# A change to a kernel

A Trainium2 kernel in Tile. Each change is traced through the code before it is run; then its result is given, and at the end why.

## The inputs

From the reference program:

~~~python
D_MODEL = 2048
BATCH = 1
SEQ = 512
DEPTH = 2
DEC_BATCH = 8
DEC_SEQ = 16
PAST_LEN = 256
CHUNK = 64
N_A = DEPTH // 2
N_B = DEPTH - N_A
EXPAND_A = 2
E_A = EXPAND_A * D_MODEL
POOL_WINDOWS = (2, 4, 8, 16)
N_POOL_GROUPS = len(POOL_WINDOWS)
G_A = E_A // N_POOL_GROUPS
POOL_PAD = max(POOL_WINDOWS) - 1
N_HEADS = 16
HEAD_DIM = D_MODEL // N_HEADS
W_B = N_HEADS * HEAD_DIM
Q_BLOCK = 128
EPS = 1e-6
F_BIAS_MEAN = 3.0
kernel_name = 'yoco_pool_fox_streaming_step'
_drawn_inputs = setup_inputs
def setup_inputs(seed: int = 0) -> dict:
    key = jax.random.key(seed)
    ks = jax.random.split(key, 20)
    f32 = jnp.float32
    nrm = lambda k, s: jax.random.normal(k, s, f32)
    return {
        'x_prompt': nrm(ks[0], (BATCH, SEQ, D_MODEL)),
        'x_sample': nrm(ks[1], (DEC_BATCH, DEC_SEQ, D_MODEL)),
        'cache_k': nrm(ks[2], (DEC_BATCH, PAST_LEN, N_HEADS, HEAD_DIM)),
        'cache_v': nrm(ks[3], (DEC_BATCH, PAST_LEN, N_HEADS, HEAD_DIM)),
        'cache_logf': jax.nn.log_sigmoid(F_BIAS_MEAN + nrm(ks[4], (DEC_BATCH, PAST_LEN, N_HEADS))),
        'state_pool': nrm(ks[5], (N_A, DEC_BATCH, POOL_PAD, E_A)),
        'norm_a': 1.0 + 0.02 * nrm(ks[6], (N_A, D_MODEL)),
        'w_in_a': nrm(ks[7], (N_A, D_MODEL, 2 * E_A)) * D_MODEL ** -0.5,
        'w_grp_a': nrm(ks[8], (N_A, N_POOL_GROUPS, G_A, G_A)) * G_A ** -0.5,
        'scale_a': 1.0 + 0.02 * nrm(ks[9], (N_A, E_A)),
        'w_out_a': nrm(ks[10], (N_A, E_A, D_MODEL)) * E_A ** -0.5,
        'norm_kv': 1.0 + 0.02 * nrm(ks[11], (D_MODEL,)),
        'w_kv': nrm(ks[12], (D_MODEL, 2 * W_B + N_HEADS)) * D_MODEL ** -0.5,
        'b_f': F_BIAS_MEAN + 0.1 * nrm(ks[13], (N_HEADS,)),
        'norm_b': 1.0 + 0.02 * nrm(ks[14], (N_B, D_MODEL)),
        'w_in_b': nrm(ks[15], (N_B, D_MODEL, 2 * W_B)) * D_MODEL ** -0.5,
        'w_out_b': nrm(ks[16], (N_B, W_B, D_MODEL)) * W_B ** -0.5,
        'norm_f': 1.0 + 0.02 * nrm(ks[17], (D_MODEL,)),
    }
def setup_inputs(seed=0):
    import zlib
    import numpy as np
    out = dict(_drawn_inputs(seed))
    spreads = {}
    factors = {'cache_logf': 8.6,
     'norm_a': 2.772,
     'scale_a': 5.918,
     'norm_kv': 2.903,
     'norm_b': 8.0,
     'norm_f': 7.971}
    for name, (base, spread) in spreads.items():
        noise = np.random.default_rng([zlib.crc32(name.encode()), seed]).standard_normal(out[name].shape)
        drawn = base * np.exp(spread * noise) if base else spread * noise
        out[name] = __import__('jax').numpy.asarray(drawn.astype(out[name].dtype))
    for name, factor in factors.items():
        out[name] = (out[name] * factor).astype(out[name].dtype)
    return out
~~~

## The kernel

This version passes the check below. Parts that the changes do not touch are left out, as marked.

~~~python
import numpy as np
from contextlib import ExitStack
import concourse.bass as bass
import concourse.tile as tile
from concourse import mybir
from concourse._compat import with_exitstack
from concourse.masks import make_identity
F32 = mybir.dt.float32
F32R = mybir.dt.float32r
AF = mybir.ActivationFunctionType
ALU = mybir.AluOpType
AX = mybir.AxisListType
PSUM = bass.MemoryType.PSUM
DRAM = bass.MemoryType.DRAM
P = 128
D = 2048
KT = D // P
NP = 512
NB = 8
NI = 16
NS = NB * NI
NT = NP + NS
TT = NT // P
HALF = NT // 2
E_A = 4096
G_A = 1024
PAST = 256
H = 16
PAD = 15
EPS = 1e-6
NEG = -1.0e30
SEG = PAD + NI
UW = PAD + NP + NB * SEG
@with_exitstack
def tile_yoco_step(ctx, tc, i, o):
    nc = tc.nc
# ... lines 37 to 44 stand in the diff
                                channel_multiplier=cm)
    def newton_rsqrt(pool, v, r, shape, tag):
        a = pool.tile(shape, F32, tag=tag, name=tag)
        nc.scalar.activation(a, v, AF.Sqrt)
        nc.vector.reciprocal(r, a)
        nc.vector.tensor_tensor(a, r, r, op=ALU.mult)
        nc.vector.tensor_tensor(a, a, v, op=ALU.mult)
        nc.vector.tensor_scalar(a, a, -0.5, 1.5, op0=ALU.mult, op1=ALU.add)
        nc.vector.tensor_tensor(r, r, a, op=ALU.mult)
    ident = const.tile([P, P], F32, name="ident")
    make_identity(nc, ident)
    inv = const.tile([P, 16], F32, name="inv")
    for t in range(16):
# ... lines 58 to 83 stand in the diff
            try:
                next(work[0])
                return
            except StopIteration:
                work.pop(0)
    def make_ones(pool, tag):
        t = pool.tile([P, P], F32, tag=tag, name="ones")
        nc.vector.memset(t, 1.0)
# ... lines 92 to 101 stand in the diff
            src, scale = loads.pop(0)
            raw = wp.tile([P, 512], F32, tag="raw", name="raw", bufs=4)
            dma(raw.rearrange("p (k n) -> p k n", n=src.shape[-1]), src)
            raws.append([raw, scale])
    def scale_next(n):
        if len(raws) > n and raws[n][1] is not None:
            r = raws[n][0].rearrange("p (k n) -> p k n", n=P)
            nc.vector.tensor_tensor(r, r, raws[n][1].unsqueeze(2).to_broadcast([P, 4, P]), op=ALU.mult)
            raws[n][1] = None
    def split_next():
        if raws:
            scale_next(0)
            hi = wp.tile([P, 512], F32R, tag="whi", name="whi", bufs=3)
            lo = wp.tile([P, 512], F32R, tag="wlo", name="wlo", bufs=3)
            raw = raws.pop(0)[0]
            nc.scalar.activation(hi, raw, AF.Copy)
            scale_next(0)
            nc.vector.tensor_tensor(lo, raw, hi.bitcast(F32), op=ALU.subtract)
            parts.append((hi, lo))
    def prime():
        for _ in range(4):
            fetch()
        split_next()
        fetch()
        split_next()
        fetch()
    def chunk():
        split_next()
        fetch()
        return parts.pop(0)
    def proj(also=None):
        pp = ps.tile([P, 2, 512], F32, tag="mm", name="mmb", bufs=2)
        for c in range(4):
            wh, wl = (w.rearrange("p (k n) -> p k n", n=P) for w in chunk())
            for k in range(4):
                kk = 4 * c + k
                mm3(pp, wh[:, k, :], wl[:, k, :], xh[:, kk, :], xl[:, kk, :], kk == 0, kk == KT - 1)
                if kk % 2:
                    if also is not None and kk > 1:
                        next(also, None)
# ... lines 142 to 152 stand in the diff
    for h in range(H):
        queue(wkv, h * P, nkv_c)
        queue(wkv, D + h * P, nkv_c)
        if 0 < h < H - 1:
            queue(winb, D + (h - 1) * P, nb_c)
        queue(winb, h * P, nb_c)
    for h in (H - 2, H - 1):
# ... lines 160 to 442 stand in the diff
        scC = dram.tile([P, PAST], F32, name="scC")
        scN = dram.tile([H, NS], F32, name="scN")
        def rows_of(dst, t):
            for j in range(4):
                js = slice(32 * j, 32 * j + 32)
                store(dst[:, js].rearrange("(i r) c -> r i c", r=32), t[js])
        def key_rows(h, kt):
            kn = pb.tile([P, NT // 32, 32], F32, tag="kn", name="kn")
            nc.vector.transpose(kn.rearrange("p i c -> p (i c)"), kt)
            rows_of(o["k_prompt"][0, :, h, :], kn[:, : NP // 32])
            yield
            rows_of(o["k_sample"][:, :, h, :].rearrange("b s d -> (b s) d"), kn[:, NP // 32 :])
        def k_block(h, pp=None):
            if pp is None:
                pp = proj()
            kt = pb.tile([P, NT], F32, tag="kt", name="kt", bufs=2)
            nc.vector.tensor_tensor(halves(kt), pp[:, :, :HALF], halves(R), op=ALU.mult)
            kh = pb.tile([P, NP], F32R, tag="kh", name="kh")
            kl = pb.tile([P, NP], F32R, tag="kl", name="kl")
            split(kh, kl, kt[:, :NP])
            return kt, kh, kl
        def v_block(h, kt):
            pp = proj(key_rows(h, kt))
            vt = pb.tile([P, NT], F32, tag="vt", name="vt")
# ... lines 467 to 483 left out
        def forget(pi, wr):
            bf = pi.tile([P, H], F32, name="bf")
            dma(bf, i["b_f"].partition_broadcast(P))
            ones = make_ones(pi, "ones")
# ... lines 488 to 525 left out
            pl = ps.tile([P, 2, 512], F32, tag="mm", name="pl", bufs=2)
# ... lines 527 to 644 left out
        def attn(h, kt, kh, kl, v, q_, fk, kc, vc):
# ... lines 646 to 695 left out
            pr = [pk2.tile([P, (t + 1) * P], F32, tag=f"p{t}", name="pr") for t in range(4)]
# ... lines 697 to 730 left out
            pt3 = pk2.tile([P, P], F32, tag="p0", name="pt3")
# ... lines 732 to 744 left out
            po = psb.tile([P, 512], F32, tag="s", name="po", bufs=2)
# ... lines 746 to 767 left out
        with tc.tile_pool(name="pi", bufs=1) as pi:
# ... lines 769 to 782 left out
        pk2 = ctx2.enter_context(tc.tile_pool(name="pk2", bufs=1))
        og = big.tile([P, H, NT], F32, tag="acc", name="og")
# ... lines 785 to 801 left out
    oh = big.tile([P, H, NT], F32R, tag="xh", name="oh")
    ol = big.tile([P, H, NT], F32R, tag="xl", name="ol")
    yn = big.tile([P, TT, D], F32, tag="acc", name="yn")
    with tc.tile_pool(name="pc", bufs=1) as pc, tc.tile_pool(name="psc", bufs=1, space=PSUM) as psc:
        nf = pc.tile([P, D], F32, name="nf")
        dma(nf, i["norm_f"].partition_broadcast(P))
        ssq = pc.tile([P, TT, 4], F32, name="ssq")
        def mmx(out, t, wh, wl, k, first, last, passes=(0, 1, 2)):
            ts = slice(t * P, (t + 1) * P)
# ... lines 811 to 813 left out
        def rows_done(out, t, n):
            y = yn[:, t, n * 512 : (n + 1) * 512]
            nc.vector.tensor_tensor(y, out, y, op=ALU.add)
            junk = pc.tile([P, 512], F32, tag="junk", name="junk", bufs=2)
            nc.scalar.activation(junk, y, AF.Square, accum_out=ssq[:, t, n : n + 1])
            nc.vector.tensor_tensor(y, y, nf[:, n * 512 : (n + 1) * 512], op=ALU.mult)
        def sum_rows(t):
            pre = pc.tile([P, 1], F32, tag="pre", name="pre", bufs=2)
            nc.vector.tensor_reduce(pre, ssq[:, t, :3], axis=AX.X, op=ALU.add)
            nc.vector.tensor_scalar(pre, pre, 1.0 / D, EPS, op0=ALU.mult, op1=ALU.add)
            return pre
        def finish_rows(t, pre):
            last = ssq[:, t, 3:]
            a, v, r = (pc.tile([P, 1], F32, tag=g, name=g, bufs=2) for g in ("a", "v", "r"))
            nc.scalar.activation(a, last, AF.Sqrt, scale=1.0 / D, bias=pre)
            nc.vector.scalar_tensor_tensor(v, last, 1.0 / D, pre, op0=ALU.mult, op1=ALU.add)
            nc.vector.reciprocal(r, a)
            nc.vector.scalar_tensor_tensor(a, r, r, v, op0=ALU.mult, op1=ALU.mult)
            nc.vector.tensor_scalar(a, a, -0.5, 1.5, op0=ALU.mult, op1=ALU.add)
            nc.vector.tensor_tensor(r, r, a, op=ALU.mult)
            dst = o["y_prompt"][0][t * P : (t + 1) * P, :] if t < 4 else o["y_sample"].rearrange("b s d -> (b s) d")
            for q, (c0, c1) in enumerate(((0,512),(512,1024),(1024,2048))):
                y = yn[:, t, c0:c1]
                if q % 2:
                    nc.scalar.activation(y, y, AF.Copy, scale=r)
                else:
                    nc.vector.tensor_scalar_mul(y, y, r)
                store(dst[:, c0:c1], y)
        def load_stream(n):
            xt = pc.tile([P, TT, 512], F32, tag="fh", name="xt")
# ... lines 844 to 850 stand in the diff
            cs = slice(n * 512, (n + 1) * 512)
            u = [ps.tile([P, 2, 512], F32, tag="mm", name="mmf", bufs=2) for _ in range(2)]
            f = psc.tile([P, 512], F32, tag="f", name="f", bufs=2)
            outs = [u[0][:, 0, :], u[0][:, 1, :], u[1][:, 0, :], u[1][:, 1, :], f]
            if n < 3:
                ws = []
                if n == 0:
                    for q in range(4):
                        load_stream(q)
                for k in range(H):
                    if n == 0:
                        split(oh[:, k, :], ol[:, k, :], og[:, k, :])
                        wh, wl = (w.unsqueeze(1) for w in chunk())
                    else:
                        wh, wl = wchunk(woutb[:, k, cs].unsqueeze(1), 1, 512)
                    if k < H - 2:
                        for passes in ((0,), (1,), (2,)) if n + k == 0 else ((0, 1, 2),):
                            for t in range(TT):
                                mmx(outs[t], t, wh[:, 0], wl[:, 0], k, k == 0, False, passes)
                    else:
                        ws.append((wh, wl, k))
                for t in range(TT):
                    for wh, wl, k in ws:
                        mmx(outs[t], t, wh[:, 0], wl[:, 0], k, False, k == H - 1)
                    rows_done(outs[t], t, n)
            else:
                fh = pc.tile([P, H, 512], F32R, tag="fh", name="fh")
                fl = pc.tile([P, H, 512], F32R, tag="fl", name="fl")
                for k in range(H):
                    raw = wp.tile([P, 1, 512], F32, tag="raw", name="raw", bufs=4)
# ... lines 881 to 903 left out
    for name, shape in _OUTS:
# ... lines 905 to 909 left out
~~~

## The check

Each version is built for the chip and then run in the instruction-level simulator with its race detector on. The run must end, and the outputs must be finite and agree with the reference within bounds. A version can fail by a data race, a semaphore race, a deadlock, NaN or inf, wrong values, a read of memory that it has not written, or a refusal by the build. The simulator fills memory that was never written with NaN and refuses most reads of bytes that still belong to an earlier tile. Tile gives a tile its slot at its first write; tiles of one tag take their slots in the order in which the code first writes them, while other ready work may be reordered; a deadlock over slots is found when the kernel is built.

## Change 1, to the kernel above

~~~diff
--- before.py
+++ after.py
@@ -37,8 +37,6 @@
     dma = nc.sync.dma_start
     store = nc.sync.dma_start
     const = ctx.enter_context(tc.tile_pool(name="const", bufs=1))
-    big = ctx.enter_context(tc.tile_pool(name="big", bufs=1))
-    wp = ctx.enter_context(tc.tile_pool(name="wp", bufs=1))
     dram = ctx.enter_context(tc.tile_pool(name="dram", bufs=1, space=DRAM))
     def csel(t, view, pattern, op, fill, base, cm):
         nc.gpsimd.affine_select(out=view, in_=view, pattern=pattern, compare_op=op, fill=fill, base=base,
@@ -58,26 +56,11 @@
         nc.vector.memset(inv[:, t : t + 1], 1.0 / (t + 1))
     cols = const.tile([P, 80], F32, name="cols")
     na_c, sc_c, nkv_c, nb_c = cols[:, 0:16], cols[:, 16:48], cols[:, 48:64], cols[:, 64:80]
-    R = const.tile([P, NT], F32, name="R")
-    ps = ctx.enter_context(tc.tile_pool(name="ps", bufs=1, space=PSUM))
     def split(hi, lo, x, pin=False):
         a = nc.scalar.activation(hi, x, AF.Copy)
         if pin:
             tc.keep_in_program_order(a)
         nc.vector.tensor_tensor(lo, x, hi.bitcast(F32), op=ALU.subtract)
-    def wchunk(src, nk, nn, scale=None, pin=False):
-        raw = wp.tile([P, nk, nn], F32, tag="raw", name="raw", bufs=4)
-        dma(raw, src)
-        if scale is not None:
-            nc.vector.tensor_tensor(raw, raw, scale.unsqueeze(2).to_broadcast([P, nk, nn]), op=ALU.mult)
-        hi = wp.tile([P, nk, nn], F32R, tag="whi", name="whi", bufs=3)
-        lo = wp.tile([P, nk, nn], F32R, tag="wlo", name="wlo", bufs=3)
-        split(hi, lo, raw, pin)
-        return hi, lo
-    def mm3(acc_, wh, wl, xh, xl, first, last):
-        for w, x, f, l in ((wh, xh, first, False), (wh, xl, False, False), (wl, xh, False, last)):
-            for s in range(2):
-                nc.tensor.matmul(acc_[:, s, :HALF], w, x[:, s * HALF : (s + 1) * HALF], start=f, stop=l)
     work = []
     def tick():
         while work:
@@ -92,10 +75,340 @@
         return t
     def halves(t):
         return t.rearrange("p (s n) -> p s n", s=2)
+    def transpose(out, x, n=P):
+        nc.tensor.transpose(out, x, ident[:n, :n])
+    win = i["w_in_a"][0].rearrange("(kt p) n -> p kt n", p=P)
+    wkv = i["w_kv"].rearrange("(kt p) n -> p kt n", p=P)
+    winb = i["w_in_b"][0].rearrange("(kt p) n -> p kt n", p=P)
+    woutb = i["w_out_b"][0].rearrange("(kt p) n -> p kt n", p=P)
+    wout = i["w_out_a"][0].rearrange("(kt p) n -> p kt n", p=P)
+    PROD = (("m1", 1, 1), ("m6", 6, 6), ("m5", 3, 4), ("m7", 2, 5), ("m2", 5, 3), ("m3", 7, 2), ("m4", 4, 7))
+    xquad = [dram.tile([4 * P, NT], F32, name=f"xacc{j}") for j in range(4)]
+    xacc = [xquad[j // 2][j % 2 * 2 * P : (j % 2 + 1) * 2 * P, :] for j in range(8)]
+    dscr = [dram.tile([2 * P, NT], F32, name=f"dscr{j}") for j in range(16)]
+    gscr = [dram.tile([2 * P, NT], F32, name=f"gscr{j}") for j in range(16)]
+    def pair_rows(t):
+        return t.rearrange("(k p) n -> p k n", p=P)
+    ordered = ctx.enter_context(ExitStack())
+    ordered.enter_context(tc.manual_schedule(engines={mybir.EngineType.PE}))
+    with ExitStack() as sa:
+        psa = sa.enter_context(tc.tile_pool(name="psa", bufs=1, space=PSUM))
+        xs = sa.enter_context(tc.tile_pool(name="xs", bufs=1))
+        wa = sa.enter_context(tc.tile_pool(name="wa", bufs=1))
+        def tbank():
+            return psa.tile([P, 512], F32, tag="t", name="tb")
+        def xtile(shape, dt, name):
+            return xs.tile(shape, dt, tag="xs", name=name, bufs=16)
+        loads, raws, parts = [], [], []
+        def fetch():
+            if loads:
+                w8 = wa.tile([P, 2, 8, P], F32, tag="w8", name="w8", bufs=3)
+                dma(w8.rearrange("p a (b s) n -> p (a b) (s n)", b=2)[:, :, : 2 * P], loads.pop(0))
+                raws.append(w8)
+        def prep():
+            if raws:
+                w8 = raws.pop(0)
+                nc.vector.tensor_tensor(w8[:, :, 2:4, :], w8[:, :, 1:5:3, :], w8[:, :, 0:1, :].to_broadcast([P, 2, 2, P]),
+                                        op=ALU.subtract)
+                nc.vector.tensor_tensor(w8[:, :, 6, :], w8[:, :, 3, :], w8[:, :, 1, :], op=ALU.add)
+                nc.vector.tensor_tensor(w8[:, :, 7, :], w8[:, :, 6, :], w8[:, :, 5, :], op=ALU.subtract)
+                wh = wa.tile([P, 2, 7, P], F32R, tag="wh", name="wh", bufs=2)
+                wl = wa.tile([P, 2, 7, P], F32R, tag="wl", name="wl", bufs=2)
+                split(wh, wl, w8[:, :, 1:, :])
+                parts.append((wh, wl))
+        def queue(src, nkt):
+            for s in range(nkt // 4):
+                loads.append(src[:, 4 * s : 4 * s + 4, :])
+        def pair(kps, hook=None):
+            pp = {m: psa.tile([P, 512], F32, tag=m, name=m)[:, :HALF] for m, _, _ in PROD}
+            for s in range(len(kps) // 2):
+                wh, wl = parts.pop(0)
+                prep()
+                fetch()
+                for kk in range(2):
+                    kp = 2 * s + kk
+                    h, l = kps[kp]
+                    for m, a, b in PROD:
+                        for q, (w, x) in enumerate(((wh, h), (wh, l), (wl, h))):
+                            nc.tensor.matmul(pp[m], w[:, kk, a - 1, :], x[:, b - 1, :], start=kp + q == 0,
+                                             stop=kp == len(kps) - 1 and q == 2)
+                    if hook is not None:
+                        hook(kp)
+                    tick()
+            return pp
+        def combine(pp, dst):
+            def put(name, x, p, op):
+                for out, c in dst(name):
+                    nc.vector.tensor_tensor(out, x[:, c], pp[p][:, c], op=op) if len(out.shape) == 2 else \
+                        nc.vector.tensor_tensor(out, x[:, c].rearrange("p (b s) -> p b s", s=NI),
+                                                pp[p][:, c].rearrange("p (b s) -> p b s", s=NI), op=op)
+            v, u, e = (cm_.tile([P, HALF], F32, tag=f"c{x}", name=f"c{x}") for x in "vue")
+            nc.scalar.activation(v, pp["m1"], AF.Copy)
+            nc.vector.tensor_tensor(u, v, pp["m6"], op=ALU.add)
+            nc.vector.tensor_tensor(e, u, pp["m5"], op=ALU.subtract)
+            put("c22", e, "m7", ALU.subtract)
+            nc.vector.tensor_tensor(u, u, pp["m7"], op=ALU.subtract)
+            put("c11", v, "m2", ALU.add)
+            put("c12", e, "m3", ALU.subtract)
+            put("c21", u, "m4", ALU.subtract)
+        WHERE = {"c22": 0, "c21": 1, "c12": 2, "c11": 3}
+        def into(x4):
+            return lambda name: [(x4[:, WHERE[name], :], slice(0, HALF))]
+        def x4tile(name="x4"):
+            return cm_.tile([P, 4, HALF], F32, tag="x4", name=name, bufs=2)
+        def tbuild(x4, t, eng=None):
+            eng = eng or nc.vector
+            h = xtile([P, 7, HALF], F32R, "xh")
+            l = xtile([P, 7, HALF], F32R, "xl")
+            eng.tensor_tensor(t[:, 0, :], x4[:, 0, :], x4[:, 1, :], op=ALU.subtract)
+            nc.scalar.activation(h[:, 0:3, :], x4[:, 1:4, :], AF.Copy)
+            eng.tensor_tensor(t[:, 1, :], x4[:, 2, :], x4[:, 0, :], op=ALU.add)
+            eng.tensor_tensor(t[:, 2, :], x4[:, 2, :], t[:, 0, :], op=ALU.add)
+            nc.vector.tensor_tensor(l[:, 0:3, :], x4[:, 1:4, :], h[:, 0:3, :].bitcast(F32), op=ALU.subtract)
+            eng.tensor_tensor(t[:, 3, :], t[:, 2, :], x4[:, 3, :], op=ALU.subtract)
+            nc.scalar.activation(h[:, 3:7, :], t, AF.Copy)
+            nc.vector.tensor_tensor(l[:, 3:7, :], t, h[:, 3:7, :].bitcast(F32), op=ALU.subtract)
+            return h, l
+        def u_cols(g, p):
+            c0 = g * G_A + p * 2 * P
+            return win[:, :, c0 : c0 + 2 * P]
+        def g_cols(g, p):
+            c0 = E_A + g * G_A + p * 2 * P
+            return win[:, :, c0 : c0 + 2 * P]
+        gp = [(g, p) for g in range(4) for p in range(4)]
+        units = [("u", *gp[0])]
+        for n in range(1, 16):
+            units += [("u", *gp[n]), ("g", *gp[n - 1])]
+        units += [("g", *gp[15])]
+        for kind, g, p in units:
+            queue((u_cols if kind == "u" else g_cols)(g, p), KT)
+        for g in range(4):
+            wg = i["w_grp_a"][0, g].rearrange("(kt p) n -> p kt n", p=P)
+            for p in range(4):
+                queue(wg[:, :, p * 2 * P : (p + 1) * 2 * P], 8)
+            for c in range(8):
+                queue(wout[:, g * 8 : g * 8 + 8, c * 2 * P : (c + 1) * 2 * P], 8)
+        kps = []
+        with tc.tile_pool(name="p0", bufs=1) as p0:
+            turned = ["m1", "m6", "m5", "m7", "m2", "m3", "m4"]
+            nbank = [0]
+            def bank(name):
+                nbank[0] += 1
+                return psa.tile([P, 4, P], F32, tag=turned[nbank[0] % 7], name=name)
+            def load_rows(names, c0):
+                rows = p0.tile([96, P], F32, tag="rows", name="rows")
+                r0 = 0
+                for nm in names:
+                    v = i[nm] if len(i[nm].shape) == 1 else i[nm][0]
+                    n = v.shape[0] // P
+                    dma(rows[r0 : r0 + n, :], v.rearrange("(r c) -> r c", c=P))
+                    r0 += n
+                pc = tbank()
+                transpose(pc[:, :r0], rows[:r0, :], r0)
+                nc.vector.tensor_copy(cols[:, c0 : c0 + r0], pc[:, :r0])
+            idle = p0.tile([P, P], F32, name="idle")
+            nc.vector.memset(idle, 0.0)
+            warm = bank("warm")
+            for _ in range(8):
+                nc.tensor.matmul(warm[:, 0, :], idle, idle, start=True, stop=True)
+            ssq = p0.tile([P, TT, 2], F32, name="ssq")
+            xt = []
+            for t in range(TT):
+                x = xtile([P, D], F32, "xt")
+                src = i["x_prompt"][0][t * P : (t + 1) * P, :] if t < 4 else i["x_sample"].rearrange("b s d -> (b s) d")
+                for q in range(2):
+                    dma(x[:, q * 1024 : (q + 1) * 1024], src[:, q * 1024 : (q + 1) * 1024])
+                xt.append(x)
+                if t == 0:
+                    load_rows(("norm_a",), 0)
+                    fetch()
+                if t == 2:
+                    fetch()
+            load_rows(("scale_a", "norm_kv", "norm_b"), 16)
+            x4s = [xtile([P, 4, HALF], F32, "x4") for _ in range(7)] + [p0.tile([P, 4, HALF], F32, name="x47")]
+            fetch()
+            for t in range(TT):
+                ts = slice(t * P, (t + 1) * P)
+                for q in range(2):
+                    junk = p0.tile([P, 1024], F32, tag="junk", name="junk")
+                    nc.scalar.activation(junk, xt[t][:, q * 1024 : (q + 1) * 1024], AF.Square, accum_out=ssq[:, t, q : q + 1])
+                v = p0.tile([P, 1], F32, tag="v", name="v", bufs=2)
+                nc.vector.tensor_reduce(v, ssq[:, t, :], axis=AX.X, op=ALU.add)
+                nc.vector.tensor_scalar(v, v, 1.0 / D, EPS, op0=ALU.mult, op1=ALU.add)
+                rs = p0.tile([P, 1], F32, tag="rs", name="rs", bufs=2)
+                newton_rsqrt(p0, v, rs, [P, 1], "nr")
+                st = xtile([P, KT, P], F32, "st")
+                for q in range(4):
+                    b = bank("tr")
+                    for j in range(4):
+                        transpose(b[:, j, :], xt[t][:, (4 * q + j) * P : (4 * q + j + 1) * P])
+                    nc.scalar.activation(st[:, 4 * q : 4 * q + 4, :], b, AF.Copy)
+                for j in range(8):
+                    store(pair_rows(xacc[j])[:, :, ts], st[:, 2 * j : 2 * j + 2, :])
+                nc.vector.tensor_scalar_mul(xt[t], xt[t], rs)
+                for q in range(4):
+                    b = bank("tn")
+                    for j in range(4):
+                        transpose(b[:, j, :], xt[t][:, (4 * q + j) * P : (4 * q + j + 1) * P])
+                    for j in range(2):
+                        ks = slice(4 * q + 2 * j, 4 * q + 2 * j + 2)
+                        nc.vector.tensor_tensor(x4s[2 * q + j].rearrange("p (k s) n -> p k (s n)", k=2)[:, :, ts],
+                                                b[:, 2 * j : 2 * j + 2, :],
+                                                na_c[:, ks].unsqueeze(2).to_broadcast([P, 2, P]), op=ALU.mult)
+                if t == 2:
+                    prep()
+            prep()
+            for j in range(8):
+                tt = p0.tile([P, 4, HALF], F32, tag="tt", name="tt")
+                kps.append(tbuild(x4s[j], tt, nc.gpsimd if j % 2 else None))
+        cm_ = sa.enter_context(tc.tile_pool(name="cm_", bufs=1, reuse_waits="tile"))
+        last = [None]
+        with tc.tile_pool(name="pu", bufs=1, reuse_waits="tile") as pu:
+            def u_pair(g, p):
+                c0 = g * G_A + p * 2 * P
+                w = 2 << g
+                if p == 0:
+                    last[0] = pu.tile([P, 8, PAD], F32, tag="pp", name="last")
+                lst = last[0]
+                st = pu.tile([NB * PAD, 2 * P], F32, tag="st", name="st")
+                dma(st, i["state_pool"][0].rearrange("b s e -> (b s) e")[:, c0 : c0 + 2 * P])
+                ubs = [pu.tile([P, UW], F32, tag="ub", name="ub", bufs=2) for _ in range(2)]
+                segs = [ub[:, PAD + NP :].rearrange("p (b s) -> p b s", s=SEG) for ub in ubs]
+                def states(kp):
+                    if kp == 6:
+                        pv = tbank()
+                        for b in range(2):
+                            transpose(pv[:, b * P : b * P + NB * PAD], st[:, b * P : (b + 1) * P], NB * PAD)
+                        for b in range(2):
+                            nc.gpsimd.memset(ubs[b][:, :PAD], 0.0)
+                            nc.scalar.activation(segs[b][:, :, :PAD],
+                                                 pv[:, b * P : b * P + NB * PAD].rearrange("p (b s) -> p b s", s=PAD), AF.Copy)
+                pp = pair(kps, states)
+                def dst(name):
+                    b = WHERE[name] // 2
+                    if WHERE[name] % 2 == 0:
+                        return [(ubs[b][:, PAD : PAD + HALF], slice(0, HALF))]
+                    return [(ubs[b][:, PAD + HALF : PAD + NP], slice(0, NP - HALF)),
+                            (segs[b][:, :, PAD:], slice(NP - HALF, HALF))]
+                combine(pp, dst)
+                uss = []
+                for b in range(2):
+                    ub, seg = ubs[b], segs[b]
+                    us = pu.tile([P, NB * PAD], F32, tag="us", name="us", bufs=2)
+                    uss.append(us)
+                    nc.scalar.activation(us.rearrange("p (b s) -> p b s", s=PAD), seg[:, :, NI:], AF.Copy)
+                    nc.scalar.activation(lst[:, 2 * p + b, :], ub[:, NP : NP + PAD], AF.Copy)
+                    cur, sh = ub, 1
+                    for lv in range(g + 1):
+                        nx = pu.tile([P, UW], F32, tag=f"s{lv % 2}", name="sw")
+                        e0 = 2 * sh - 1
+                        nc.gpsimd.tensor_tensor(nx[:, e0:], cur[:, e0:], cur[:, e0 - sh : UW - sh], op=ALU.add)
+                        cur, sh = nx, sh * 2
+                    dd = pu.tile([P, NT], F32, tag=f"s{(g + 1) % 2}", name="dd")
+                    nc.vector.tensor_tensor(dd[:, : w - 1], cur[:, PAD : PAD + w - 1], inv[:, : w - 1], op=ALU.mult)
+                    nc.vector.tensor_tensor(dd[:, : w - 1], dd[:, : w - 1], ub[:, PAD : PAD + w - 1], op=ALU.subtract)
+                    nc.vector.scalar_tensor_tensor(dd[:, w - 1 : NP], cur[:, PAD + w - 1 : PAD + NP], 1.0 / w,
+                                                   ub[:, PAD + w - 1 : PAD + NP], op0=ALU.mult, op1=ALU.subtract)
+                    cseg = cur[:, PAD + NP :].rearrange("p (b s) -> p b s", s=SEG)
+                    nc.vector.scalar_tensor_tensor(dd[:, NP:].rearrange("p (b s) -> p b s", s=NI), cseg[:, :, PAD:], 1.0 / w,
+                                                   seg[:, :, PAD:], op0=ALU.mult, op1=ALU.subtract)
+                    store(dscr[4 * g + p][b * P : (b + 1) * P, :], dd)
+                work.append(pool_rows(g, p, uss, lst))
+            def pool_rows(g, p, uss, lst):
+                c0 = g * G_A + p * 2 * P
+                yield
+                yield
+                for b in range(2):
+                    yield
+                    tq = tbank()
+                    transpose(tq[: NB * PAD, :P], uss[b])
+                    po = pu.tile([NB * PAD, P], F32, tag="po", name="po")
+                    nc.scalar.activation(po, tq[: NB * PAD, :P], AF.Copy)
+                    store(o["pool_sample"][0].rearrange("b s e -> (b s) e")[:, c0 + b * P : c0 + (b + 1) * P], po)
+                if p == 3:
+                    yield
+                    tq = tbank()
+                    transpose(tq[: 8 * PAD, :P], lst.rearrange("p n s -> p (n s)"))
+                    pq = pu.tile([8 * PAD, P], F32, tag="po", name="pq")
+                    nc.scalar.activation(pq, tq[: 8 * PAD, :P], AF.Copy)
+                    for n in range(8):
+                        e0 = g * G_A + n * P
+                        store(o["pool_prompt"][0, 0][:, e0 : e0 + P], pq[n * PAD : (n + 1) * PAD, :])
+            def gate_pair(g, p):
+                pp = pair(kps)
+                sg = x4tile("sg")
+                combine(pp, into(sg))
+                for b in range(2):
+                    v = sg[:, 2 * b : 2 * b + 2, :]
+                    nc.scalar.activation(v, v, AF.Silu)
+                store(pair_rows(gscr[4 * g + p]), sg.rearrange("p (k s) n -> p k (s n)", k=2))
+            for kind, g, p in units[:-1]:
+                (u_pair if kind == "u" else gate_pair)(g, p)
+            while work:
+                tick()
+        gate_pair(*units[-1][1:])
+        with tc.tile_pool(name="py", bufs=1, reuse_waits="tile") as py:
+            def ttile():
+                return py.tile([P, 4, HALF], F32, tag="tt", name="tt")
+            def load4(t, pool=None, name="x4"):
+                x4 = x4tile(name) if pool is None else pool.tile([P, 4, HALF], F32, tag="y4", name=name)
+                dma(x4.rearrange("p (k s) n -> p k (s n)", k=2), pair_rows(t))
+                return x4
+            def d_side(g, out):
+                for j in range(4):
+                    x4 = load4(dscr[4 * g + j], py, "dd4")
+                    yield
+                    out.append(tbuild(x4, ttile()))
+                    yield
+            def y_pair(g, p, dk, out):
+                sg = py.tile([P, 2, NT], F32, tag="sg", name="sg4")
+                dma(sg, pair_rows(gscr[4 * g + p]))
+                pp = pair(dk)
+                m4 = x4tile("m4")
+                combine(pp, into(m4))
+                for b in range(2):
+                    e = g * 8 + p * 2 + b
+                    v = m4[:, 2 * b : 2 * b + 2, :].rearrange("p s n -> p (s n)")
+                    nc.vector.scalar_tensor_tensor(v, v, sc_c[:, e : e + 1], sg[:, b, :], op0=ALU.mult, op1=ALU.mult)
+                out.append(tbuild(m4, ttile()))
+            def out_pair(g, c, mk):
+                pp = pair(mk)
+                x4 = x4tile("o4")
+                combine(pp, into(x4))
+                nc.gpsimd.dma_start(pair_rows(xacc[c]), x4.rearrange("p (k s) n -> p k (s n)", k=2), accum_op=ALU.add)
+            dk = []
+            for _ in d_side(0, dk):
+                pass
+            for g in range(4):
+                mk = []
+                for p in range(4):
+                    y_pair(g, p, dk, mk)
+                nd = []
+                if g < 3:
+                    work.append(d_side(g + 1, nd))
+                for c in range(8):
+                    out_pair(g, c, mk)
+                while work:
+                    tick()
+                dk = nd
+    big = ctx.enter_context(tc.tile_pool(name="big", bufs=1, reuse_waits="tile"))
+    wp = ctx.enter_context(tc.tile_pool(name="wp", bufs=1, reuse_waits="tile"))
+    ps = ctx.enter_context(tc.tile_pool(name="ps", bufs=1, space=PSUM, reuse_waits="tile"))
+    def wchunk(src, nk, nn, scale=None, pin=False):
+        raw = wp.tile([P, nk, nn], F32, tag="raw", name="raw", bufs=4)
+        dma(raw, src)
+        if scale is not None:
+            nc.vector.tensor_tensor(raw, raw, scale.unsqueeze(2).to_broadcast([P, nk, nn]), op=ALU.mult)
+        hi = wp.tile([P, nk, nn], F32R, tag="whi", name="whi", bufs=3)
+        lo = wp.tile([P, nk, nn], F32R, tag="wlo", name="wlo", bufs=3)
+        split(hi, lo, raw, pin)
+        return hi, lo
+    def mm3(acc_, wh, wl, xh, xl, first, last):
+        for w, x, f, l in ((wh, xh, first, False), (wh, xl, False, False), (wl, xh, False, last)):
+            for s in range(2):
+                nc.tensor.matmul(acc_[:, s, :HALF], w, x[:, s * HALF : (s + 1) * HALF], start=f, stop=l)
     def tbank():
         return ps.tile([P, 512], F32, tag="t", name="tb", bufs=2)
-    def transpose(out, x, n=P):
-        nc.tensor.transpose(out, x, ident[:n, :n])
     loads, raws, parts = [], [], []
     def fetch():
         if loads:
@@ -142,11 +455,6 @@
                     if also is None or kk != 3:
                         tick()
         return pp
-    win = i["w_in_a"][0].rearrange("(kt p) n -> p kt n", p=P)
-    wkv = i["w_kv"].rearrange("(kt p) n -> p kt n", p=P)
-    winb = i["w_in_b"][0].rearrange("(kt p) n -> p kt n", p=P)
-    woutb = i["w_out_b"][0].rearrange("(kt p) n -> p kt n", p=P)
-    wout = i["w_out_a"][0].rearrange("(kt p) n -> p kt n", p=P)
     def queue(src, c0, scale):
         for c in range(4):
             loads.append((src[:, 4 * c : 4 * c + 4, c0 : c0 + P], scale[:, 4 * c : 4 * c + 4]))
@@ -160,283 +468,41 @@
         queue(winb, D + h * P, nb_c)
     for k in range(H):
         loads.append((woutb[:, k, :512].unsqueeze(1), None))
+    R = big.tile([P, NT], F32, name="R")
     xh = big.tile([P, KT, NT], F32R, tag="xh", name="xh")
     xl = big.tile([P, KT, NT], F32R, tag="xl", name="xl")
     acc = big.tile([P, KT, NT], F32, tag="acc", name="acc")
-    ordered = ctx.enter_context(ExitStack())
-    ordered.enter_context(tc.manual_schedule(engines={mybir.EngineType.PE}))
-    with tc.tile_pool(name="pa", bufs=1) as pa, tc.tile_pool(name="psa", bufs=1, space=PSUM) as psa:
-        count = [0]
-        def psmm():
-            count[0] += 1
-            if count[0] % 3 == 0:
-                return psa.tile([P, 2, 512], F32, tag="mmx", name="mmx")
-            return ps.tile([P, 2, 512], F32, tag="mm", name="mm", bufs=2)
-        def load_rows(names, c0):
-            rows = pa.tile([96, P], F32, tag="s0", name="rows")
-            r0 = 0
-            for nm in names:
-                v = i[nm] if len(i[nm].shape) == 1 else i[nm][0]
-                n = v.shape[0] // P
-                dma(rows[r0 : r0 + n, :], v.rearrange("(r c) -> r c", c=P))
-                r0 += n
-            pc = tbank()
-            transpose(pc[:, :r0], rows[:r0, :], r0)
-            nc.vector.tensor_copy(cols[:, c0 : c0 + r0], pc[:, :r0])
-        xq = [pa.tile([P, 4, TT, 256], F32, tag=t, name="xq") for t in ("dh", "dl")]
-        ssq = pa.tile([P, TT, 2], F32, tag="mh", name="ssq", bufs=2)
-        idle = pa.tile([P, P], F32, tag="s1", name="idle")
-        nc.vector.memset(idle, 0.0)
-        warm = psa.tile([P, 2, 512], F32, tag="mmx", name="warm")
-        for _ in range(8):
-            nc.tensor.matmul(warm[:, 0, :P], idle, idle, start=True, stop=True)
-        def load_eighth(e):
-            x = xq[e // 4][:, e % 4]
-            cs = slice(e * 256, (e + 1) * 256)
-            if e == 0:
-                load_rows(("norm_a",), 0)
-            dma(x[:, 4, :], i["x_sample"].rearrange("b s d -> (b s) d")[:, cs])
-            dma(x[:, :4, :], i["x_prompt"][0].rearrange("(t p) d -> p t d", p=P)[:, :, cs])
-        def turn_eighth(e):
-            x = xq[e // 4][:, e % 4]
-            ks = slice(2 * e, 2 * e + 2)
-            tp = ps.tile([P, 2, P], F32, tag="t", name="tp", bufs=2)
-            for j in range(2):
-                transpose(tp[:, j, :], x[:, 4, j * P : (j + 1) * P])
-            xg = pa.tile([P, 2, P], F32, tag="tmp", name="xg")
-            nc.vector.tensor_tensor(xg, tp, na_c[:, ks].unsqueeze(2).to_broadcast([P, 2, P]), op=ALU.mult)
-            split(xh[:, ks, NP:], xl[:, ks, NP:], xg)
-            nc.scalar.activation(acc[:, ks, NP:], tp, AF.Copy)
-            yield
-            for j in range(2):
-                k = 2 * e + j
-                if j:
-                    tp = psa.tile([P, 512], F32, tag="mmx", name="tpx")
-                else:
-                    tp = tbank()
-                for t in range(4):
-                    transpose(tp[:, t * P : (t + 1) * P], x[:, t, j * P : (j + 1) * P])
-                nc.scalar.activation(xh[:, k, :NP], tp, AF.Copy, scale=na_c[:, k : k + 1])
-                nc.vector.scalar_tensor_tensor(xl[:, k, :NP], tp, na_c[:, k : k + 1], xh[:, k, :NP].bitcast(F32),
-                                               op0=ALU.mult, op1=ALU.subtract)
-                if j or e % 2:
-                    nc.vector.tensor_copy(acc[:, k, :NP], tp)
-                else:
-                    nc.scalar.activation(acc[:, k, :NP], tp, AF.Copy)
-                yield
-        def squares(q, t):
-            junk = pa.tile([P, 4, 256], F32, tag="sg", name="junk")
-            nc.scalar.activation(junk, xq[q][:, :, t, :], AF.Square, accum_out=ssq[:, t, q : q + 1])
-        def norm_rows():
-            ones = make_ones(pa, "s0")
-            v = pa.tile([P, TT], F32, tag="nv", name="v")
-            nc.vector.tensor_reduce(v, ssq, axis=AX.X, op=ALU.add)
-            nc.vector.tensor_scalar(v, v, 1.0 / D, EPS, op0=ALU.mult, op1=ALU.add)
-            rs = pa.tile([P, TT], F32, tag="s1", name="rs")
-            newton_rsqrt(pa, v, rs, [P, TT], "nr")
-            dg = pa.tile([P, TT, P], F32, tag="ub", name="dg")
-            nc.vector.tensor_tensor(dg, ident.unsqueeze(1).to_broadcast([P, TT, P]), rs.unsqueeze(2).to_broadcast([P, TT, P]),
-                                    op=ALU.mult)
-            pr = psa.tile([P, 2, 512], F32, tag="mmx", name="pr")
-            for t in range(TT):
-                nc.tensor.matmul(pr[:, t // 4, t % 4 * P : (t % 4 + 1) * P], ones, dg[:, t, :], start=True, stop=True)
-            nc.scalar.activation(R[:, :NP], pr[:, 0, :], AF.Copy)
-            nc.scalar.activation(R[:, NP:], pr[:, 1, :P], AF.Copy)
-        def gemm_pair(src, nkt, xs, before=None, hook=None):
-            pp = [psmm(), psmm()]
-            for c in range(nkt // 2):
-                if before is not None:
-                    before(c)
-                if hook is None or c == 0:
-                    nxt = wchunk(src[:, 2 * c : 2 * c + 2, :], 2, 2 * P)
-                wh, wl = nxt
-                if hook is not None and c + 1 < nkt // 2:
-                    nxt = wchunk(src[:, 2 * c + 2 : 2 * c + 4, :], 2, 2 * P, pin=c < 2)
-                for b in range(2):
-                    for k in range(2):
-                        kk = 2 * c + k
-                        xhi, xlo = xs(kk)
-                        mm3(pp[b], wh[:, k, b * P : (b + 1) * P], wl[:, k, b * P : (b + 1) * P], xhi, xlo, kk == 0,
-                            kk == nkt - 1)
-                        if hook is not None:
-                            hook(c, 2 * b + k)
-                    if hook is None:
-                        tick()
-            return pp
-        def xs(k):
-            return xh[:, k, :], xl[:, k, :]
-        def u_pair(g, p, last, before=None, hook=None):
-            c0 = g * G_A + p * 2 * P
-            w = 2 << g
-            st = pa.tile([NB * PAD, 2 * P], F32, tag="st", name="st")
-            dma(st, i["state_pool"][0].rearrange("b s e -> (b s) e")[:, c0 : c0 + 2 * P])
-            prev = [None]
-            def states(c):
-                if before is not None:
-                    before(c)
-                if c == 7:
-                    prev[0] = tbank()
-                    for b in range(2):
-                        transpose(prev[0][:, b * P : b * P + NB * PAD], st[:, b * P : (b + 1) * P], NB * PAD)
-            pp = gemm_pair(win[:, :, c0 : c0 + 2 * P], KT, xs, states, hook)
-            uss = []
-            for b in range(2):
-                us = pa.tile([P, NB * PAD], F32, tag="us", name="us")
-                uss.append(us)
-                ub = pa.tile([P, UW], F32, tag="ub", name="ub")
-                seg = ub[:, PAD + NP :].rearrange("p (b s) -> p b s", s=SEG)
-                nc.gpsimd.memset(ub[:, :PAD], 0.0)
-                nc.scalar.activation(seg[:, :, :PAD], prev[0][:, b * P : b * P + NB * PAD].rearrange("p (b s) -> p b s", s=PAD),
-                                     AF.Copy)
-                nc.vector.tensor_tensor(ub[:, PAD : PAD + HALF], pp[b][:, 0, :HALF], R[:, :HALF], op=ALU.mult)
-                nc.vector.tensor_tensor(ub[:, PAD + HALF : PAD + NP], pp[b][:, 1, : NP - HALF], R[:, HALF:NP],
-                                        op=ALU.mult)
-                nc.vector.tensor_tensor(seg[:, :, PAD:], pp[b][:, 1, NP - HALF : HALF].rearrange("p (b s) -> p b s", s=NI),
-                                        R[:, NP:].rearrange("p (b s) -> p b s", s=NI), op=ALU.mult)
-                nc.scalar.activation(us.rearrange("p (b s) -> p b s", s=PAD), seg[:, :, NI:], AF.Copy)
-                nc.scalar.activation(last[:, 2 * p + b, :], ub[:, NP : NP + PAD], AF.Copy)
-                cur, sh = ub, 1
-                for lv in range(g + 1):
-                    nx = pa.tile([P, UW], F32, tag=f"s{lv % 2}", name="sw")
-                    e0 = 2 * sh - 1
-                    nc.vector.tensor_tensor(nx[:, e0:], cur[:, e0:], cur[:, e0 - sh : UW - sh], op=ALU.add)
-                    cur, sh = nx, sh * 2
-                dd = pa.tile([P, NT], F32, tag="tmp", name="dd")
-                nc.vector.tensor_tensor(dd[:, : w - 1], cur[:, PAD : PAD + w - 1], inv[:, : w - 1], op=ALU.mult)
-                nc.vector.tensor_tensor(dd[:, : w - 1], dd[:, : w - 1], ub[:, PAD : PAD + w - 1], op=ALU.subtract)
-                nc.vector.scalar_tensor_tensor(dd[:, w - 1 : NP], cur[:, PAD + w - 1 : PAD + NP], 1.0 / w,
-                                               ub[:, PAD + w - 1 : PAD + NP], op0=ALU.mult, op1=ALU.subtract)
-                cseg = cur[:, PAD + NP :].rearrange("p (b s) -> p b s", s=SEG)
-                nc.vector.scalar_tensor_tensor(dd[:, NP:].rearrange("p (b s) -> p b s", s=NI), cseg[:, :, PAD:], 1.0 / w,
-                                               seg[:, :, PAD:], op0=ALU.mult, op1=ALU.subtract)
-                split(d8[0][:, 2 * p + b, :], d8[1][:, 2 * p + b, :], dd)
-            work.append(pool_rows(g, p, uss, last))
-        def pool_rows(g, p, uss, last):
-            c0 = g * G_A + p * 2 * P
-            yield
-            yield
-            for b in range(2):
-                for _ in range(3):
-                    yield
-                tq = tbank()
-                transpose(tq[: NB * PAD, :P], uss[b])
-                po = pa.tile([NB * PAD, P], F32, tag="po", name="po")
-                nc.scalar.activation(po, tq[: NB * PAD, :P], AF.Copy)
-                store(o["pool_sample"][0].rearrange("b s e -> (b s) e")[:, c0 + b * P : c0 + (b + 1) * P], po)
-            if p == 3:
-                yield
-                tq = tbank()
-                transpose(tq[: 8 * PAD, :P], last.rearrange("p n s -> p (n s)"))
-                pq = pa.tile([8 * PAD, P], F32, tag="po", name="pq")
-                nc.scalar.activation(pq, tq[: 8 * PAD, :P], AF.Copy)
-                for n in range(8):
-                    e0 = g * G_A + n * P
-                    store(o["pool_prompt"][0, 0][:, e0 : e0 + P], pq[n * PAD : (n + 1) * PAD, :])
-        def gate_pair(g, p):
-            c0 = E_A + g * G_A + p * 2 * P
-            pp = gemm_pair(win[:, :, c0 : c0 + 2 * P], KT, xs)
-            sg = pa.tile([P, 2, NT], F32, tag="sg", name="sg")
-            for b in range(2):
-                nc.vector.tensor_tensor(halves(sg[:, b, :]), pp[b][:, :, :HALF], halves(R), op=ALU.mult)
-                nc.scalar.activation(sg[:, b, :], sg[:, b, :], AF.Silu)
-            return sg
-        def y_pair(g, p, sg):
-            wg = i["w_grp_a"][0, g].rearrange("(kt p) n -> p kt n", p=P)
-            pp = gemm_pair(wg[:, :, p * 2 * P : (p + 1) * 2 * P], 8, lambda k: (d8[0][:, k, :], d8[1][:, k, :]))
-            mh = pa.tile([P, 2, NT], F32R, tag="mh", name="mh", bufs=2)
-            ml = pa.tile([P, 2, NT], F32R, tag="ml", name="ml", bufs=2)
-            for b in range(2):
-                t = sg[:, b, :]
-                e = g * 8 + p * 2 + b
-                nc.vector.scalar_tensor_tensor(halves(t), pp[b][:, :, :HALF], sc_c[:, e : e + 1], halves(t), op0=ALU.mult,
-                                               op1=ALU.mult)
-                split(mh[:, b, :], ml[:, b, :], t)
-            return mh, ml
-        def out_pairs(g, p, m, after=None):
-            k0 = g * 8 + p * 2
-            for c in range(8):
-                pp = gemm_pair(wout[:, k0 : k0 + 4, c * 2 * P : (c + 1) * 2 * P], 4,
-                               lambda k: (m[k // 2][0][:, k % 2, :], m[k // 2][1][:, k % 2, :]))
-                for b in range(2):
-                    a = halves(acc[:, 2 * c + b, :])
-                    nc.vector.tensor_tensor(a, pp[b][:, :, :HALF], a, op=ALU.add)
-                    if after is not None and c < 7:
-                        after(2 * c + b)
-        d8 = []
-        turns = []
-        def start(c):
-            if c == 0:
-                load_eighth(0)
-                for _ in turn_eighth(0):
-                    pass
-            if c == 7:
-                load_rows(("scale_a", "norm_kv", "norm_b"), 16)
-            for t in ((), (), (), (0,), (1,), (2,), (3,), (4,))[c]:
-                squares(0, t)
-            if c == 7:
-                for t in range(TT):
-                    squares(1, t)
-        def start_turn(c, u):
-            if u == 0 and c < 7:
-                load_eighth(c + 1)
-                turns.append(turn_eighth(c + 1))
-            if u < 3 and c < 7:
-                next(turns[-1], None)
-            if c == 7 and u == 1:
-                norm_rows()
-                d8.extend(pa.tile([P, 8, NT], F32R, tag=t, name=t) for t in ("dh", "dl"))
-        pend = None
-        for g in range(4):
-            last = pa.tile([P, 8, PAD], F32, tag="pp", name="last")
-            for p in range(4):
-                u_pair(g, p, last, *((start, start_turn) if g + p == 0 else ()))
-                if pend is not None:
-                    out_pairs(*pend)
-                    pend = None
-            m = []
-            for p in range(4):
-                sg = gate_pair(g, p)
-                if p == 2:
-                    out_pairs(g, 0, m)
-                    m = []
-                m.append(y_pair(g, p, sg))
-            pend = (g, 2, m)
-        xh = big.tile([P, KT, NT], F32R, tag="xh", name="xh2")
-        xl = big.tile([P, KT, NT], F32R, tag="xl", name="xl2")
-        sq = pa.tile([P, NT], F32, tag="s0", name="sq")
-        def after(k):
+    for j in range(8):
+        dma(acc[:, 2 * j : 2 * j + 2], pair_rows(xacc[j]))
+    prime()
+    with tc.tile_pool(name="pn", bufs=1) as pn:
+        sq = pn.tile([P, NT], F32, name="sq")
+        for k in range(KT):
             split(xh[:, k, :], xl[:, k, :], acc[:, k, :])
             if k == 0:
                 nc.scalar.activation(sq, acc[:, k, :], AF.Square)
             else:
-                s = pa.tile([P, NT], F32, tag="tmp", name="sqk")
+                s = pn.tile([P, NT], F32, tag="sqk", name="sqk", bufs=2)
                 nc.scalar.activation(s, acc[:, k, :], AF.Square)
                 nc.gpsimd.tensor_tensor(sq, sq, s, op=ALU.add)
-        out_pairs(*pend, after)
-        prime()
-        R = const.tile([P, NT], F32, tag="R", name="R2")
         def norm_stream():
-            after(14)
-            yield
-            after(15)
-            yield
-            yield
-            ones = make_ones(pa, "us")
-            v = pa.tile([P, NT], F32, tag="ub", name="v2")
+            for _ in range(6):
+                yield
+            ones = make_ones(pn, "ones")
+            v = pn.tile([P, NT], F32, name="v2")
             for s in range(2):
                 pr = tbank()
                 nc.tensor.matmul(pr[:, :HALF], ones, sq[:, s * HALF : (s + 1) * HALF], start=True, stop=True)
                 nc.vector.tensor_scalar(v[:, s * HALF : (s + 1) * HALF], pr[:, :HALF], 1.0 / D, EPS, op0=ALU.mult,
                                         op1=ALU.add)
-            newton_rsqrt(pa, v, R, [P, NT], "s1")
+            newton_rsqrt(pn, v, R, [P, NT], "nr2")
         work.append(norm_stream())
         pk0 = proj()
-    xres = dram.tile([D, NT], F32, name="xres")
-    for q in range(4):
-        store(xres.rearrange("(k p) n -> p k n", p=P)[:, 4 * q : 4 * q + 4], acc[:, 4 * q : 4 * q + 4])
+        while work:
+            tick()
     with ExitStack() as ctx2:
-        pb = ctx2.enter_context(tc.tile_pool(name="pb", bufs=1))
-        psb = ctx2.enter_context(tc.tile_pool(name="psb", bufs=1, space=PSUM))
+        pb = ctx2.enter_context(tc.tile_pool(name="pb", bufs=1, reuse_waits="tile"))
+        psb = ctx2.enter_context(tc.tile_pool(name="psb", bufs=1, space=PSUM, reuse_waits="tile"))
         Fq = pb.tile([P, 4, H], F32, name="Fq")
         FqS = pb.tile([P, H], F32, name="FqS")
         scP = dram.tile([H, NP], F32, name="scP")
@@ -844,7 +910,7 @@
             for a in range(4):
                 at = slice(32 * a, 32 * a + 32)
                 dma(xt[at].rearrange("p t (j r) -> p t j r", r=32),
-                    xres[n * 512 : (n + 1) * 512].rearrange("(j c) (t a r) -> a c t j r", c=32, a=4, r=32)[a])
+                    xquad[n].rearrange("(j c) (t a r) -> a c t j r", c=32, a=4, r=32)[a])
             for t in range(TT):
                 nc.vector.transpose(yn[:, t, n * 512 : (n + 1) * 512], xt[:, t])
         for n in range(4):
~~~

### Trace

1. Hunks in order.
 - `big` and `wp` leave the head of the kernel.
 - `R`, `ps`, `wchunk` and `mm3` also move down.
 - A new first layer is added. Pool `psa` has tags `t` and `m1`..`m7`. `xs` has tag `xs` with 16 slots. `wa` has `w8` x3, `wh` x2 and `wl` x2. `p0`, `cm_`, `pu` and `py` follow, with DRAM tiles `xquad`, `dscr` and `gscr`. Each block pair now takes seven products.
 - `big`, `wp` and `ps` are reopened after it with `reuse_waits="tile"`. The source views move up.
 - The old `pa` layer is removed. `acc` is loaded from `xacc`, and `pn` holds the second norm.
 - `pb` and `psb` gain `reuse_waits`. The last read uses `xquad[n]` in place of `xres`.

2. PSUM. `psa` has eight tags of one 2 KiB bank, so 8 banks. It closes with `sa` before `ps` opens. `ps` holds `mm` 2x2 plus `t` 2, so 6 banks, and `psb` comes later beside it as before. Each `m` tile uses 320 fp32 of its bank. The seven open groups sit in seven banks, so `start=kp + q == 0` clears no other group's bits.

3. SBUF bytes per partition.
 - `xs` is 16 x 7x320x4 = 143360. `wa` is 3x8192 + 4x7168 = 53248. `const` is 512+64+320 = 896.
 - `cm_` is 3x1280 + 2x5120 = 14080. `pu` is 480+1024+6208+960+6208+512 = 15392. `py` is 15360.
 - The peak is 226976, against 229376 physical. This exceeds the 212992 that the Trainium skill (SBUF) leaves after a 16 KiB descriptor scratch.
 - The passing version sums to 3456 (`const`) + 122880 (`big`) + 20480 (`wp`) + 81024 (`pa`: 40960 `dh`/`dl`, 20480 `mh`/`ml`, 6208, 2560, 5120, 3104, 512, 32, 32, 1024, 512, 480) = 227840.
 - The build's limit is therefore at least 227840, and 226976 fits. The `p0` phase is about 15.6 KB, which is smaller. The later `pn` phase is far below.

4. Is the weight layout right? The DMA puts k-tile `2a+b`, column block `s`, in `w8[:, a, 4b+s]`, so slots 0, 1, 4 and 5 are filled. `1:5:3` selects 1 and 4. With A11=slot1, A21=slot0, A22=slot4 and A12=slot5, `prep` makes 2=A11-A21, 3=A22-A21, 6=A22-A21+A11 and 7=6-A12. All eight slots are written before `w8[:, :, 1:, :]` is read. The operands have three free dims.

5. Is the data side right? With B12=x0, B11=x1, B22=x2 and B21=x3, `tbuild` gives entries 1..7 = B11, B22, B21, B12-B11, B22+B12, B22+B12-B11, and that minus B21. Let α=A22-A21 and β=B12-B11.
 - u = m1+m6 = αB22+αβ+A11B22+A11B12.
 - e = u-αβ.
 - c12 = e-(α+A11-A12)B22 = A11B12+A12B22.
 - c22 = e-(A11-A21)(B22+B12) = A22B22+A21B12.
 - c21 = u-m7-m4 = A21B11+A22B21.
 - c11 = m1+m2.
 
 All four are exact. `WHERE` sends row 2 to b=0 and column 2 to the first half, which matches `u_pair`'s `dst` (192 prompt columns, then 128 = 8x16 sample columns).

6. Slots of `xs`. First writes are xt0..4, st0, seven x4, then st1..3, which makes 16. st4 waits for a release such as xt0 or st0, and neither depends on st4. At `tbuild(0)` the seven x4 are live and 9 slots are free. Each trip takes 2 and returns 1: 9, 8, 7, 6, 5, 4, 3, then 2 for j=7, whose input is `x47` in `p0`. It fits exactly, given allocation from a free pool. Later `dk` holds 8 and `mk` 8. `nd` reuses the slots of `dk`, whose matmuls precede it.

7. Do `wh`/`wl` deadlock? Three fetches and two preps precede the first `pair`. There `parts.pop(0)` takes tile 0, and `prep()` writes tile 2 with `bufs=2` while tile 0's matmuls are emitted later. That write waits for tile 0's matmuls. Those need tile 0, `kps` and free banks, none of which needs tile 2. From the second `pair` on, banks are freed by the earlier `combine`, which is ready work and may pass the waiting split. The old `us` tile had the same form: one slot, two tiles, the first read by a later transpose. The three `w8` fetches before the first `prep` fit its three slots.

8. Load counts. Units queue 4 loads each, in the same order as they are executed. `y_pair` and `out_pair` have four pairs, so two trips, and `queue(..., 8)` makes two loads. The last trips find `raws` and `loads` empty, which both helpers test.

9. Pool rows. Ticks 1 to 3 of the next pair only yield. Tick 4 turns `uss[0]`, tick 5 turns `uss[1]`, and tick 6 turns `lst` when p is 3. The next `us` and `last` writes need these after `combine`, which is later. For g=3 the sums use s0, s1, s0, s1 and `dd` uses s0, whose holder has been consumed. For g=0, `nx` is s0 and `dd` is s1. Reads of `cur` start at `e0-sh`, which is written. `while work: tick()` drains inside `pu`.

10. Norm and columns. `xt` is copied to `st` raw, then scaled in place by `rs`, then multiplied by `na_c` after the transpose. The in-place write follows the raw transposes through tracked dependencies. `load_rows` fills columns 0:16, then 64 rows into 16:80. `x4s[2q+j]` holds k-tiles 4q+2j and 4q+2j+1, matching `kps[kp]`.

11. Engine rules. The `gpsimd` operations touch only SBUF. Each `combine` instruction has one PSUM input. The accumulating DMA is issued from GpSimd, which the Trainium skill (DMA) requires.

12. Does `accum_op` race on `xacc[c]`? The first contents are five stored column slices per tile, covering 640 columns. Each g adds once to each `xacc[c]`. The DMA page warns that accumulates on the same bytes must wait for the earlier one. These are Tile-tracked DRAM tiles, so WAW and RAW waits are generated, across queues too. The load into `acc` and the final `xquad[n]` read follow in the same way. Row n*512 of `xres` equals row 0 of `xquad[n]`.

13. Second norm. `norm_stream` yields six times and issues its matmuls at tick 7 of 8 in `proj`. `sq` depends only on `acc`, so nothing cycles. `R` is written there, before `k_block` reads it.

14. Open points. The meaning of `reuse_waits` is not printed, and the descriptor scratch for the GpSimd DMA is not shown. Rounding grows somewhat in the seven-product form, but hi and lo are built after the sums, so it stays near fp32.

15. Weighing. No fault was met. The riskiest new access is the accumulate into `xacc[c]`, closed by tile-tracked waits on `xquad`. Next is the two-slot `wh`, closed in step 7. The forecast is a pass, with the remaining doubt on the build side and on rounding.

Verdict before the run: it passes the check (chance of passing: 77 in 100).

### Result

The version passed the check. It also gave the right result on a Trainium2 chip.

## Why change 1 passed

A near version deadlocked:

~~~text
DeadlockException: Deadlock detected!
Tile xl_668 (needed by I-673, InstTensorTensor from kernel.py::167) is waiting for a slot of tag 'xs' of pool 'xs' (bufs=16); all of that tag's slots are held by x4_187, xh_590, xh_601, xh_612, xh_623, xh_634, xh_645, xh_656, xh_667, xl_591, xl_602, xl_613, xl_624, xl_635, xl_646, xl_657.
Tile wh_852 (needed by I-854, InstActivation from kernel.py::60) is waiting for a slot of tag 'wh' (without tag= or offset=, a tile's tag is its name) of pool 'wa' (bufs=2); all of that tag's slots are held by wh_750, wh_801.
[cut]
~~~

From that version to this one (the hunks that bear on the fault; 6 others are left out):

~~~diff
--- before.py
+++ after.py
@@ -226,5 +226,5 @@
                     fetch()
             load_rows(("scale_a", "norm_kv", "norm_b"), 16)
-            x4s = [xtile([P, 4, HALF], F32, "x4") for _ in range(8)]
+            x4s = [xtile([P, 4, HALF], F32, "x4") for _ in range(7)] + [p0.tile([P, 4, HALF], F32, name="x47")]
             fetch()
             for t in range(TT):
@@ -260,9 +260,9 @@
             prep()
             for j in range(8):
-                tt = p0.tile([P, 4, HALF], F32, tag="tt", name="tt", bufs=2)
+                tt = p0.tile([P, 4, HALF], F32, tag="tt", name="tt")
                 kps.append(tbuild(x4s[j], tt, nc.gpsimd if j % 2 else None))
-        cm_ = sa.enter_context(tc.tile_pool(name="cm_", bufs=1))
+        cm_ = sa.enter_context(tc.tile_pool(name="cm_", bufs=1, reuse_waits="tile"))
         last = [None]
-        with tc.tile_pool(name="pu", bufs=1) as pu:
+        with tc.tile_pool(name="pu", bufs=1, reuse_waits="tile") as pu:
             def u_pair(g, p):
                 c0 = g * G_A + p * 2 * P
~~~

The tightest place is tag `xs`, with `bufs=16`. The eight `tbuild` calls must leave sixteen tiles live, one `xh` and one `xl` each, while still reading `x4s`.

Seven `x4` tiles in `xs` leave 9 slots. Each trip takes 2 and frees its `x4`, so the trips start with 9, 8, 7, 6, 5, 4, 3 and 2 free. The last trip needs exactly 2. Its input is `[p0.tile([P, 4, HALF], F32, name="x47")]`, outside the tag.

The near version put all eight inputs in `xs`, so its last trip started with 1 free slot. Its message lists `x4_187`, eight `xh` and seven `xl`, which is 16, while `xl_668` waits. The instruction that needs it is likely `nc.vector.tensor_tensor(l[:, 0:3, :], x4[:, 1:4, :], ...)`, itself a reader of the `x4` that holds the slot, so nothing can free one.

The second entry, `wh_852` behind `wh_750` and `wh_801`, is likely a consequence: their matmuls come in a `pair` that also needs the last `xl`.

The extra 5120 bytes of `x47` are paid for by `tt` going from `bufs=2` to one buffer, so `p0` stays at 15584 bytes. The deciding rule, that a first write waits while all slots of a tag are held, comes from the message.

The trace in hindsight. The forecast was right. Step 6 decided it: "9, 8, 7, 6, 5, 4, 3, then 2 for j=7, whose input is `x47` in `p0`" recounts exactly and names the line the near version lacked. Step 3's totals, 226976 and 227840, recount. Step 7 relied on ready work passing a waiting split, and steps 6 and 12 on builder behaviour (slot allocation, waits on DRAM tiles). The passed build and race detector settle these for this program. Step 14's doubts over `reuse_waits`, descriptor scratch and rounding are settled only as far as this kernel passes in simulator and on chip; what `reuse_waits` does remains unprinted.

To carry over. When a loop turns input tiles into more output tiles under one tag, count the free slots at the start of the last trip, with the input still being read, against that trip's new tiles.
